# A change to a kernel

A Trainium2 kernel in raw Bass. Each change is traced through the code before it is run; then its result is given, and at the end why.

## The inputs

From the reference program:

~~~python
D_MODEL = 1024
BATCH = 1
SEQ = 256
DEPTH = 2
GRID_W = 64
NA_HEADS = 8
NA_HEAD_DIM = 64
NA_WIDTH = NA_HEADS * NA_HEAD_DIM
NA_ROWS = 8
NA_COLS = 16
Q_BLOCK_COLS = 16
KEY_BAND_COLS = Q_BLOCK_COLS + NA_COLS
N_COL_BLOCKS = GRID_W // Q_BLOCK_COLS
F_GROUPS = 4
F_GROUP_DIM = 128
F_WIDTH = F_GROUPS * F_GROUP_DIM
IN_COLS = 3 * NA_WIDTH + F_WIDTH + 2 * D_MODEL
D_FF = 2816
RMS_EPS = 1e-6
D_MIX = D_MODEL
N_MIXERS = 4
D_GROUP = D_MIX // N_MIXERS
MLA_HEADS = 4
MLA_Q_RANK = D_MODEL // 4
MLA_KV_RANK = D_MODEL // 8
MLA_NOPE = 64
MLA_ROPE = 32
MLA_V = D_GROUP // MLA_HEADS
ROPE_THETA = 10000.0
CONV_WIDTH = 3
CONV_CH = D_GROUP
POOL_WINDOWS = (2, 4, 8, 16)
POOL_GROUPS = len(POOL_WINDOWS)
POOL_CH = D_GROUP // POOL_GROUPS
SWA_HEADS = 4
SWA_KV_HEADS = 2
SWA_HEAD_DIM = D_GROUP // SWA_HEADS
SWA_WINDOW = 128
BLOCK = 128
D_FF_2 = -(-8 * D_MODEL // (3 * 256)) * 256
D_IN = sum(IN_SPLITS)
_drawn_inputs = setup_inputs
def setup_inputs(seed=0):
    out = dict(first_inputs(seed))
    for name, value in second_inputs(seed + 1).items():
        if name != "x":
            out[name + "_2"] = value
    return out
def setup_inputs(seed=0):
    import zlib
    import numpy as np
    out = dict(_drawn_inputs(seed))
    spreads = {}
    factors = {}
    for name, (base, spread) in spreads.items():
        noise = np.random.default_rng([zlib.crc32(name.encode()), seed]).standard_normal(out[name].shape)
        drawn = base * np.exp(spread * noise) if base else spread * noise
        out[name] = __import__('jax').numpy.asarray(drawn.astype(out[name].dtype))
    for name, factor in factors.items():
        out[name] = (out[name] * factor).astype(out[name].dtype)
    return out
~~~

## The kernel

This version passes the check below. Parts that the changes do not touch are left out, as marked.

~~~python
from contextlib import ExitStack
import numpy as np
import concourse.bass as bass
from concourse import mybir
F32 = mybir.dt.float32
F32R = mybir.dt.float32r
ACT = mybir.ActivationFunctionType
ALU = mybir.AluOpType
AX = mybir.AxisListType
P = 128
D = 1024
T = 256
TT = T // P
# ... lines 14 to 19 stand in the diff
BANK = 512
UNIT = 4 * BANK
SLOTS = 3
GRID_W, NA_H, NA_D, NA_COLS = 64, 8, 64, 16
GRID_H = T // GRID_W
RPB_R, RPB_C = 15, 31
NA_SCALE = NA_D ** -0.5
NA_DR = 2 * GRID_H - 1
# ... lines 28 to 95 left out
    return out
class Signals:
# ... lines 98 to 105 stand in the diff
        self.gain_m_landed = sem("gain_m_landed")
        self.gain_f_landed = sem("gain_f_landed")
# ... lines 108 to 116 left out
        self.x_written0 = sem("x_written0")
# ... lines 118 to 126 left out
        self.ffn_t0_done = sem("ffn_t0_done")
# ... lines 128 to 133 left out
        self.mixa_t0_done = sem("mixa_t0_done")
# ... lines 135 to 160 left out
        self.mixb_t0_done = sem("mixb_t0_done")
# ... lines 162 to 195 left out
        self.mla_scores = sem("mla_scores")
# ... lines 197 to 219 left out
def build(nc, a, out):
    with ExitStack() as ctx:
# ... lines 222 to 224 left out
            return ctx.enter_context(nc.psum_tensor(name, [P, BANK], F32))
        s = Signals(lambda name: ctx.enter_context(nc.semaphore(name)))
# ... lines 227 to 233 stand in the diff
        x = sb("x", [P, TT, D])
        xn = sb("xn", [P, TT, D])
# ... lines 236 to 239 left out
        gain_a = sb("gain_a", [P, D])
        gain_m = sb("gain_m", [P, D])
        gain_f = sb("gain_f", [P, D])
# ... lines 243 to 262 left out
        squared = area(12288, D)
        gate = area(0, TT, 2 * D)
        q_nat, k_nat = area(4096, TT, BANK), area(5120, TT, BANK)
# ... lines 266 to 270 left out
        oTh, oTl, fTh, fTl = bTh[:, 0:4, :], bTl[:, 0:4, :], bTh[:, 4:8, :], bTl[:, 4:8, :]
# ... lines 272 to 300 left out
        pg = [[psum(f"pg{i}{t}") for t in range(TT)] for i in range(2)]
        acc = [psum(f"acc{i}") for i in range(4)]
# ... lines 303 to 328 left out
        def _(sp):
            def dram(t, offset, *dims):
                return bass.AP(tensor=a[t].tensor, offset=offset, ap=[list(d) for d in dims])
            def load(slot, rnd, pieces):
                sp.wait_ge(s.w_lo_ready, unit(slot, rnd) + 1)
                assert len(pieces) == 2
                for dst, src in pieces:
                    sp.dma_start(dst, src).then_inc(raw_landed[slot], 16)
            def rows(name, offset, pitch, slot, at, k, n):
                dst = raw[:, slot, at:at + k * n].rearrange("p (k n) -> p k n", k=k)
                return dst, dram(name, offset, (pitch, P), (pitch * P, k), (1, n))
            def broadcast(dst, name, offset, n, sem):
                sp.dma_start(dst, dram(name, offset, (0, P), (1, n))).then_inc(sem, 16)
            def block_units(name, l, pitch, width, col, n, first, rnd):
                for half in range(2):
                    i = first + half
                    at = l * (D * pitch) + half * (4 * P * pitch) + col
                    load(i % SLOTS, rnd + i // SLOTS,
                         [rows(name, at + 2 * u * P * pitch, pitch, i % SLOTS, 2 * u * n, 2, n) for u in range(2)])
            def ffn(w_in, w_out, l, rnd, breaks=((0, None),)):
                def gate_up(slots, rnds, j):
                    for half in range(2):
                        at = l * (D * 2 * F) + half * (4 * P * 2 * F) + j * FB
                        dst = raw[:, slots[half], :].rearrange("p (k n) -> p k n", k=4)
                        load(slots[half], rnds[half],
                             [(dst[:, :, u * FB:(u + 1) * FB], dram(w_in, at + u * F, (2 * F, P), (2 * F * P, 4), (1, FB)))
                              for u in range(2)])
                def down(slot, r, j):
                    at = l * (F * D) + j * (FB * D)
                    load(slot, r, [rows(w_out, at + k * P * D, D, slot, k * D, 1, D) for k in range(2)])
                gate_up((0, 1), (rnd, rnd), 0)
                for (begin, other), (end, _) in zip(breaks, (*breaks[1:], (STEPS - 1, None))):
                    if other:
                        other()
                    with sp.Fori(begin, end) as j:
# ... lines 364 to 366 left out
            with sp.Fori(0, DEPTH) as l:
                (r1, _, _, _), (r2, _, _, _) = ffn_stages_a(l)
                sp.wait_ge(s.xn_ready1, 8 * l + 1)
                def gain():
                    broadcast(gain_a[:, :], "ffn1_norm", l * D, D, s.gain_a_landed)
                def gains():
                    broadcast(gain_m[:, :], "mix_norm", l * D, D, s.gain_m_landed)
                    broadcast(gain_f[:, :], "ffn2_norm", l * D, D, s.gain_f_landed)
                    sp.dma_start(consts_a[:, :], a["consts_a"]).then_inc(s.consts_a_landed, 16)
                def gate_biases():
                    for t in range(TT):
                        broadcast(gate[:, t, :], "mix_gate_bias", l * 2 * D, 2 * D, s.gate_bias_landed)
                def attention_bias():
                    sp.wait_ge(s.rpb_spread, 16 * DEPTH * NA_DR)
                    for t in range(TT):
                        for r in range(2):
                            first = GRID_H - 1 - (2 * t + r)
                            src = bass.AP(tensor=spread.tensor,
                                          offset=l * (GRID_W * NA_H * NA_DR * GRID_W) + first * GRID_W,
                                          ap=[[NA_H * NA_DR * GRID_W, GRID_W], [NA_DR * GRID_W, NA_H], [1, T]])
                            sp.dma_start(bias[GRID_W * r:GRID_W * (r + 1), t, :, :], src).then_inc(s.bias_landed, 16)
                ffn("ffn1_w_in", "ffn1_w_out", l, r1, ((0, gain), (2, gains), (4, gate_biases), (6, attention_bias)))
# ... lines 389 to 391 left out
                for i, name in ((16, "f_w_out"), (17, "f_w_out"), (18, "na_w_out"), (19, "na_w_out")):
                    n = i % 2
                    load(i % SLOTS, rm + i // SLOTS,
                         [rows(name, l * (BANK * D) + 2 * u * P * D + n * BANK, D, i % SLOTS, 2 * u * BANK, 2, BANK)
                          for u in range(2)])
                for n in range(2):
                    block_units("mix_w_o", l, D, 0, n * BANK, BANK, 20 + 2 * n, rm)
                ffn("ffn2_w_in", "ffn2_w_out", l, r2)
            sp.wait_ge(s.xn_ready1, 8 * DEPTH - 1)
            broadcast(gain_m[:, :], "final_norm", 0, D, s.gain_m_landed)
            sp.dma_start(consts_b[:, 0:CB_COLS], a["consts_b"]).then_inc(s.consts_b_landed, 16)
            with sp.Fori(0, DEPTH) as l:
                rm, _, _ = mixb_stage(l)
                sp.wait_ge(s.xn_ready1, 8 * DEPTH + 6 * l + 1)
                broadcast(gain_a[:, :], "attn_norm_2", l * D, D, s.gain_a_landed)
                block_units("w_in_2", l, B_IN, 0, 0, C_COLS, 0, rm)
                broadcast(gain_f[:, :], "ffn_norm_2", l * D, D, s.gain_f_landed)
# ... lines 409 to 417 left out
                block_units("w_in_2", l, B_IN, 0, 928, BANK, 6, rm)
# ... lines 419 to 425 stand in the diff
                    slot, at = (11 + i) % SLOTS, (2 * l + 1 - i // 2) * (4 * P * D) + (i % 2) * BANK
                    load(slot, rm + (11 + i) // SLOTS,
                         [rows("w_o_2", at + 2 * u * P * D, D, slot, 2 * u * BANK, 2, BANK) for u in range(2)])
                rf, _, _, _ = ffn_stage_b(l)
                ffn("w_gate_up_2", "w_down_2", l, rf)
            sp.wait_ge(s.xn_ready1, 8 * DEPTH + 6 * DEPTH - 1)
            broadcast(gain_m[:, :], "final_norm_2", 0, D, s.gain_m_landed)
            last_round = B_START + DEPTH * B_ROUNDS - 1
            for slot in range(2):
                sp.wait_ge(s.w_lo_ready, unit(slot, last_round) + 4)
                sp.sem_inc(raw_landed[slot], 32)
            for t in range(TT):
                sp.wait_ge(s.final_done, t + 1)
                sp.dma_start(out[0, tok(t), :], xn[:, t, :]).then_inc(s.out_stored, 16)
            sp.wait_ge(s.out_stored, 16 * TT)
        @block.gpsimd
        def _(pool):
# ... lines 443 to 449 left out
            def rsqrt(mean, sums, result, n, ready, ms_sem, out_sem, count):
                pool.wait_ge(ready, count)
                pool.tensor_tensor(sums, mean, eps[:, 0:n], ALU.add).then_inc(ms_sem, 1)
                pool.wait_ge(ms_sem, count)
# ... lines 454 to 496 left out
        def _(act_e):
            def spread_table():
                rpb = a["na_rpb"].tensor
                with nc.allow_non_contiguous_dma(reason="rows of 64 keys"):
                    for l in range(DEPTH):
                        for dr in range(NA_DR):
                            row = (l * NA_H * RPB_R + (dr + 8 - GRID_H)) * RPB_C + RPB_C // 2
                            src = bass.AP(tensor=rpb, offset=row, ap=[[RPB_R * RPB_C, NA_H], [-1, GRID_W], [1, GRID_W]])
                            act_e.dma_start(spread[l, :, :, dr * GRID_W:(dr + 1) * GRID_W].rearrange("q h k -> h q k"), src).then_inc(s.rpb_spread, 16)
            def refill(slot, rnd):
                u = unit(slot, rnd)
                act_e.wait_ge(s.unit_done, u + 1)
# ... lines 509 to 515 stand in the diff
                                 accum_out=ss[:, t:t + 1]).then_inc(s.sq_ready, 1)
            def transposed_hi(t, o):
# ... lines 518 to 520 left out
                                     ACT.Copy).then_inc(s.xT_hi_ready, 1)
            def begin(rnd, n, o):
# ... lines 523 to 531 stand in the diff
                def silu(t, par):
                    act_e.activation(sg[:, t, :], pg[par][t][:, 0:FB], ACT.Silu, scale=rstd[:, t:t + 1]).then_inc(s.silu_ready, 1)
                act_e.wait_ge(s.ffn_t0_done, STEPS * f + 1)
                silu(0, 0)
                refill(0, rnd + 1)
                act_e.wait_ge(s.unit_done, unit(1, rnd) + 4)
                silu(1, 0)
                def product_hi(j, par):
                    act_e.wait_ge(s.actT_tr, STEPS * f + j + 1)
                    act_e.activation(bTh[:, 2 * par:2 * par + 2, :], pg[par][0][:, :].rearrange("p (c n) -> p c n", c=2),
                                     ACT.Copy).then_inc(s.actT_hi, 1)
                with act_e.Fori(0, (STEPS - 1) // 2) as jj:
                    for par in range(2):
                        j = 2 * jj + par
                        product_hi(j, par)
                        refill(1, rnd + j + 1)
                        act_e.wait_ge(s.ffn_t0_done, STEPS * f + j + 2)
                        silu(0, 1 - par)
                        refill(2, rnd + j + 1)
                        act_e.wait_ge(s.unit_done, unit(0, rnd + j + 1) + 4)
                        silu(1, 1 - par)
                        refill(0, rnd + j + 2)
# ... lines 554 to 556 left out
            def mixer_a(l):
                rnd, r, o = mixa_stage(l)
                begin(rnd, r, o)
                def refills(*units):
                    for i in units:
                        refill(i % SLOTS, rnd + i // SLOTS)
                def block_done(b, t):
                    if t == 0:
                        act_e.wait_ge(s.mixa_t0_done, 14 * l + b + 1)
                    else:
                        act_e.wait_ge(s.unit_done, unit(0, rnd) + 2 * b + 1 + 4)
                for b, (dst, sem) in enumerate(((q_nat, s.qk_sb), (k_nat, s.qk_sb), (v_nat, s.v_sb))):
# ... lines 569 to 578 left out
                def sigmoid(g, t):
                    act_e.wait_ge(s.gate_added, 8 * l + 2 * g + t + 1)
# ... lines 581 to 587 stand in the diff
                    if 1 <= i <= 8:
                        probs_T(i - 1)
# ... lines 590 to 606 left out
                    if i == 8:
                        for g in range(3):
                            for t in range(TT):
# ... lines 610 to 616 stand in the diff
                refills(20, 21)
                transposed_hi(0, o + 1)
                transposed_hi(1, o + 1)
                refills(22, 23, 24)
            def mixer_b(l):
                rnd, r, o = mixb_stage(l)
                begin(rnd, r, o)
                def refills(*units):
                    for i in units:
                        refill(i % SLOTS, rnd + i // SLOTS)
                def done(b, i, t):
                    if t == 0:
                        act_e.wait_ge(s.mixb_t0_done, 8 * l + b + 1)
# ... lines 630 to 641 left out
                    copy(sw_nat[:, t, :], pg[1][t][:, :], s.sw_sb, rstd[:, t:t + 1])
                sw_copy(0)
# ... lines 644 to 652 stand in the diff
                    act_e.activation(mk[:, t, :].rearrange("p (h c) -> p h c", h=MLA_H)[:, :, 0:NOPE], heads[:, :, 0:NOPE], ACT.Copy)
                    copy(mv[:, t, :].rearrange("p (h c) -> p h c", h=MLA_H), heads[:, :, NOPE:], s.knope_sb)
# ... lines 655 to 689 left out
                def group_square(n, g, t, ready, count):
                    act_e.wait_ge(ready, count)
# ... lines 692 to 697 left out
                def pair_hi(k, t):
                    half = 1 - k
                    act_e.wait_ge(s.tr_done, 4 * (o + 1) + 2 * k + t + 1)
                    act_e.activation(xTh[:, 4 * half:4 * half + 4, tok(t)], pair_bank(t)[:, :].rearrange("p (c n) -> p c n", c=4),
# ... lines 702 to 729 left out
                refills(12)
                mla_exp(2)
# ... lines 732 to 740 stand in the diff
                refills(14)
                pair_hi(1, 0)
# ... lines 743 to 749 stand in the diff
            with act_e.Fori(0, DEPTH) as l:
                for m, (rnd, f, n, o) in enumerate(ffn_stages_a(l)):
# ... lines 752 to 762 left out
        @block.vector
        def _(v):
            def refill(slot, rnd):
                v.wait_ge(s.w_hi_ready, unit(slot, rnd) + 1)
                v.tensor_tensor(wlo[:, slot, :], raw[:, slot, :], f32(whi[:, slot, :]), ALU.subtract).then_inc(s.w_lo_ready, 1)
            def operand(n, t, gain, landed, count, halves=(0, 1)):
# ... lines 769 to 775 stand in the diff
                    v.wait_ge(s.xT_hi_ready, 4 * o + 2 * t + b + 1)
                    part = slice(4 * b, 4 * b + 4)
                    v.tensor_tensor(xTl[:, part, tok(t)], pg[b][t][:, :].rearrange("p (c n) -> p c n", c=4),
                                    f32(xTh[:, part, tok(t)]), ALU.subtract).then_inc(s.xT_lo_ready, 1)
            def residual(t, n, bank, factor):
                part = x[:, t, n * BANK:(n + 1) * BANK]
                v.scalar_tensor_tensor(part, bank[:, :], factor, part, ALU.mult, ALU.add).then_inc(x_written[t], 1)
            def begin(rnd, n, o, gain):
                if gain:
                    operand(n, 0, *gain)
# ... lines 786 to 793 stand in the diff
                def product(t, par, j):
                    v.wait_ge(s.silu_ready, 2 * STEPS * f + 2 * j + t + 1)
                    v.scalar_tensor_tensor(act[:, t, :], pg[par][t][:, FB:2 * FB], rstd[:, t:t + 1], sg[:, t, :],
                                           ALU.mult, ALU.mult).then_inc(s.act_ready, 1)
                product(0, 0, 0)
                refill(0, rnd + 1)
                product(1, 0, 0)
                def product_lo(j, par):
                    v.wait_ge(s.actT_hi, STEPS * f + j + 1)
                    part = slice(2 * par, 2 * par + 2)
                    v.tensor_tensor(bTl[:, part, :], pg[par][0][:, :].rearrange("p (c n) -> p c n", c=2),
                                    f32(bTh[:, part, :]), ALU.subtract).then_inc(s.actT_lo, 1)
                with v.Fori(0, (STEPS - 1) // 2) as jj:
                    for par in range(2):
                        j = 2 * jj + par
                        product_lo(j, par)
                        refill(1, rnd + j + 1)
                        product(0, 1 - par, j + 1)
                        refill(2, rnd + j + 1)
                        product(1, 1 - par, j + 1)
                        refill(0, rnd + j + 2)
                product_lo(STEPS - 1, 0)
                def add(t, n2):
                    if t == 1 and n2 == 1:
                        v.wait_ge(s.unit_done, unit(2, rnd + STEPS - 1) + 4)
                    else:
                        v.wait_ge(s.ffn_sum_done, 3 * f + 2 * t + n2 + 1)
                    residual(t, n2, acc[2 * t + n2], factor)
                if not next_gain:
                    for t in range(TT):
                        for n2 in range(2):
                            add(t, n2)
                    return
                for n2 in range(2):
                    add(0, n2)
                    operand(n + 1, 0, *next_gain, halves=(n2,))
                add(1, 0)
                operand(n + 1, 1, *next_gain, halves=(0,))
                transposed_lo(0, o + 1, halves=(0,))
                refill(1, rnd + STEPS)
                transposed_lo(0, o + 1, halves=(1,))
                add(1, 1)
                operand(n + 1, 1, *next_gain, halves=(1,))
            def mixer_a(l, next_gain):
                rnd, r, o = mixa_stage(l)
                begin(rnd, r, o, None)
                def refills(*units):
                    for i in units:
                        refill(i % SLOTS, rnd + i // SLOTS)
                def done(b, i, t):
                    if t == 0:
                        v.wait_ge(s.mixa_t0_done, 14 * l + b + 1)
# ... lines 846 to 848 left out
                def heads_T(n, dst, t, bank):
                    v.wait_ge(s.qkT_tr, 4 * l + n + 1)
                    v.tensor_copy(dst[:, :, tok(t)], bank[:, :].rearrange("p (c n) -> p c n", c=4)).then_inc(s.qkT_sb, 1)
                for n, dst in enumerate((qT, kT)):
                    for t in range(TT):
                        heads_T(2 * n + t, dst, t, acc[2 * n + t])
# ... lines 855 to 870 left out
                def normalise(t):
                    v.wait_ge(s.na_exp, 8 * l + 4 * t + 4)
                    v.reciprocal(na_inv[:, t, :], na_sum[:, t, :]).then_inc(s.na_rinv, 1)
                    v.wait_ge(s.na_rinv, 2 * l + t + 1)
                    v.wait_ge(s.na_o_done, 8 * l + 4 * t + 4)
                    v.tensor_tensor(o_nat[:, t, :].rearrange("p (h c) -> p h c", h=NA_H),
# ... lines 877 to 887 stand in the diff
                        g = (i - 2) // 2
                        v.wait_ge(s.fT_hi, 4 * l + g + 1)
                        v.tensor_tensor(fTl[:, g, :], acc[1][:, 0:T], f32(fTh[:, g, :]), ALU.subtract).then_inc(s.fT_lo, 1)
                def mixed(n, t, g, bank):
                    return gate[:, t, g * D + n * BANK:g * D + (n + 1) * BANK]
# ... lines 893 to 897 left out
                def from_attention(n, t):
                    done(10 + n, 18 + n, t)
                    part = mixed(n, t, 0, None)
                    v.tensor_tensor(part, acc[(1, 3, 0, 2)[2 * n + t]][:, :], part, ALU.mult).then_inc(s.mix_na_ready, 1)
                    v.wait_ge(s.mix_na_ready, 4 * l + 2 * n + t + 1)
# ... lines 903 to 910 stand in the diff
                for t in range(TT):
                    v.wait_ge(s.oT_hi, 2 * l + t + 1)
                    v.tensor_tensor(oTl[:, :, tok(t)], acc[2 * t][:, :].rearrange("p (c n) -> p c n", c=4),
                                    f32(oTh[:, :, tok(t)]), ALU.subtract).then_inc(s.oT_lo, 1)
                from_fourier(1, 0)
                from_fourier(1, 1)
# ... lines 917 to 927 stand in the diff
                residual(0, 0, acc[0], 1.0)
                operand(r + 1, 0, *next_gain, halves=(0,))
                refills(23)
                done(12, 21, 1)
                residual(1, 0, acc[2], 1.0)
                operand(r + 1, 1, *next_gain, halves=(0,))
                refills(24)
                done(13, 23, 0)
                residual(0, 1, acc[1], 1.0)
                operand(r + 1, 0, *next_gain, halves=(1,))
                transposed_lo(0, o + 2)
                refills(25)
                done(13, 23, 1)
                residual(1, 1, acc[3], 1.0)
                operand(r + 1, 1, *next_gain, halves=(1,))
            def mixer_b(l, next_gain):
                rnd, r, o = mixb_stage(l)
                begin(rnd, r, o, (gain_a, s.gain_a_landed, 16 * (DEPTH + l) + 16))
                def refills(*units):
                    for i in units:
                        refill(i % SLOTS, rnd + i // SLOTS)
                def done(b, i, t):
                    if t == 0:
                        v.wait_ge(s.mixb_t0_done, 8 * l + b + 1)
                    else:
# ... lines 953 to 965 stand in the diff
                                    f32(cTh[:, :, tok(t)]), ALU.subtract).then_inc(s.cT_lo, 1)
# ... lines 967 to 994 left out
                def mla_max(i):
                    n, keys, h0, t = units_b[i]
                    v.wait_ge(s.mla_scores, 3 * l + i + 1)
# ... lines 998 to 1037 left out
                def pair_lo(k, t):
                    half = 1 - k
                    part = slice(4 * half, 4 * half + 4)
# ... lines 1041 to 1069 left out
                refills(12)
                conv_in(1)
# ... lines 1072 to 1080 stand in the diff
                scale_pair(1)
                refills(14)
                pair_lo(1, 0)
                pair_lo(1, 1)
                for n in range(2):
                    for t in range(TT):
# ... lines 1087 to 1096 stand in the diff
                    v.wait_ge(s.rstd_ready, 2 * n + t + 1)
                    v.scalar_tensor_tensor(dst[:, t, :], x[:, t, :], rstd[:, t:t + 1], gain_m[:, :], ALU.mult, ALU.mult)\
                        .then_inc(sems[t], step)
            v.sem_inc(s.w_lo_ready, SLOTS)
# ... lines 1101 to 1109 stand in the diff
                mixer_a(l, (gain_f, s.gain_f_landed, 16 * l + 16))
                ffn(*second, 0.5)
            final(6, 16 * (DEPTH + 1), x, x_written, 2)
# ... lines 1113 to 1117 left out
        def _(pe):
            def product(dst, pairs, first=True, last=True):
                for i, (xh, xl, wh, wl) in enumerate(pairs):
                    pe.matmul(dst, xh, wh, start=first and i == 0, stop=False)
# ... lines 1122 to 1126 left out
            def transposes(t, b, o):
                pe.wait_ge(xn_ready[t], 2 * o + b + 2)
                for c in range(4):
                    at = (4 * b + c) * P
                    tr = pe.transpose(pg[b][t][:, c * P:(c + 1) * P], xn[:, t, at:at + P], ident[:, :])
                tr.then_inc(s.tr_done, 1)
# ... lines 1133 to 1136 left out
            def half_block(t, half, slot, rnd, n, bank, amid=None, first=0):
                if t == 0:
                    split_ready(slot, rnd)
                for k0 in range(0, 4, 2):
                    if k0 and amid:
                        amid()
# ... lines 1143 to 1154 stand in the diff
                        mm.then_inc(t0_sem, 1)
            def first_block(slots, rnds, n, banks, t0_sem, o):
                operand_ready(0, 0, o)
                half_block(0, 0, slots[0], rnds[0], n, banks[0])
                transposes(1, 0, o)
                operand_ready(0, 1, o)
                half_block(0, 1, slots[1], rnds[1], n, banks[0], amid=lambda: transposes(1, 1, o)).then_inc(t0_sem, 1)
                for half in range(2):
                    operand_ready(1, half, o)
                    half_block(1, half, slots[half], rnds[half], n, banks[1]).then_inc(s.unit_done, 1)
            def first_tile(o):
                for b in range(2):
                    transposes(0, b, o)
            def ffn(rnd, f, n, o, alone):
                if alone[0]:
                    first_tile(o)
                first_block((0, 1), (rnd, rnd), BANK, pg[0], s.ffn_t0_done, o)
                def turn(j, par):
                    pe.wait_ge(s.act_ready, 2 * STEPS * f + 2 * j + 2)
                    for t in range(TT):
                        for c in range(2):
                            tr = pe.transpose(pg[par][0][:, c * T + t * P:c * T + (t + 1) * P], act[:, t, c * P:(c + 1) * P], ident[:, :])
                    tr.then_inc(s.actT_tr, 1)
                def added(t, par, slot, n2, k, first, last):
                    return product(acc[2 * t + n2][:, :], [(bTh[:, 2 * par + k, tok(t)], bTl[:, 2 * par + k, tok(t)],
                                                            *weights(slot, k * D + n2 * BANK, BANK))], first=first, last=last)
                def down(j, par, slot, r, first):
                    pe.wait_ge(s.actT_lo, STEPS * f + j + 1)
                    split_ready(slot, r)
                    for t in range(TT):
                        for k in range(2):
                            for n2 in range(2):
                                mm = added(t, par, slot, n2, k, first and k == 0, False)
                        if t == 0:
                            turn(j + 1, 1 - par)
                    mm.then_inc(s.unit_done, 1)
                def last_down(slot, r):
                    pe.wait_ge(s.actT_lo, STEPS * f + STEPS)
                    split_ready(slot, r)
                    for t in range(TT):
                        for n2 in range(2):
                            for k in range(2):
                                mm = added(t, 0, slot, n2, k, False, k == 1)
                            if t == 0 or n2 == 0:
                                mm.then_inc(s.ffn_sum_done, 1)
                            if t == 1:
                                if n2 == 1:
# ... lines 1202 to 1211 stand in the diff
                step(STEPS - 2, 1)
                last_down(2, rnd + STEPS - 1)
            def mixer_a(l):
# ... lines 1215 to 1222 stand in the diff
                    for t in range(TT):
                        pe.wait_ge(s.qk_sb, 4 * l + 2 * n + t + 1)
                        for c in range(4):
# ... lines 1226 to 1232 stand in the diff
                    if i >= 1:
                        pe.wait_ge(s.na_biased, 8 * l + i)
# ... lines 1235 to 1275 left out
                for i in range(10):
                    b, t = 3 + i // 2, i % 2
                    sl, rn = slots(2 * b)
# ... lines 1279 to 1284 left out
                    for half in range(2):
                        mm = half_block(t, half, sl[half], rn[half], BANK, pg[b % 2][t])
                        if t == 1:
                            mm.then_inc(s.unit_done, 1)
                    if t == 0:
                        mm.then_inc(s.mixa_t0_done, 1)
# ... lines 1291 to 1293 left out
                        attend(i - 2)
                    if 1 <= i <= 8:
# ... lines 1296 to 1304 stand in the diff
                def attention_T(t):
                    pe.wait_ge(s.na_o_sb, 2 * l + t + 1)
# ... lines 1307 to 1325 stand in the diff
                    return ((i % SLOTS, (i + 1) % SLOTS), (rnd + i // SLOTS, rnd + (i + 1) // SLOTS))
                first_tile(o)
                first_block(*slots(0), C_COLS, pg[0], s.mixb_t0_done, o)
                def latents_T():
                    for t in range(TT):
                        pe.wait_ge(s.cn_ready, 2 * l + t + 1)
# ... lines 1332 to 1338 stand in the diff
                for t in range(TT):
                    mm = product(acc[t][:, 0:nq], [(cTh[:, k, tok(t)], cTl[:, k, tok(t)], *weights(1, k * nq, nq)) for k in range(2)])
                    mm.then_inc(s.mixb_t0_done if t == 0 else s.unit_done, 1)
                split_ready(2, rnd + 1)
                for t in range(TT):
                    mm = product(acc[2 + t][:, :], [(cTh[:, 2, tok(t)], cTl[:, 2, tok(t)], *weights(2, 0, BANK))])
                    mm.then_inc(s.mixb_t0_done if t == 0 else s.unit_done, 1)
# ... lines 1346 to 1370 left out
                def mla_scores(i):
                    n, keys, h0, t = units_b[i]
                    if i == 0:
                        pe.wait_ge(s.mlaT_q_sb, 2 * l + 2)
                        pe.wait_ge(s.mlaT_k_sb, 2 * l + 2)
                    else:
                        pe.wait_ge(s.mla_biased, 3 * l + i)
                    for e in range(n):
                        mm = pe.matmul(acc[0][:, e * keys:(e + 1) * keys], mqT[0:MLA_D, h0 + e, tok(t)],
                                       mkT[0:MLA_D, h0 + e, 0:keys], start=True, stop=True)
                    mm.then_inc(s.mla_scores, 1)
# ... lines 1382 to 1420 left out
                def mla_heads_T():
                    for src, banks in ((mq, (acc[0], acc[2])), (mk, pg[1])):
                        if src is mk:
                            pe.wait_ge(s.krot_ready, 2 * l + 2)
                        for t in range(TT):
                            for h in range(MLA_H):
                                tr = pe.transpose(banks[t][0:MLA_D, h * P:(h + 1) * P], src[:, t, h * MLA_D:(h + 1) * MLA_D], ident[:, :])
# ... lines 1428 to 1458 left out
                for i in range(8):
                    b, t, half = i // 4, (i // 2) % 2, i % 2
                    u = (6, 9)[b] + half
                    mm = half_block(t, half, u % SLOTS, rnd + u // SLOTS, BANK, pg[b][t], sw_operands if i == 0 else None)
                    if t == 1:
                        mm.then_inc(s.unit_done, 1)
                    elif half == 1:
                        mm.then_inc(s.mixb_t0_done, 1)
                    if i == 0:
                        sw_heads_T()
                    if i == 1:
# ... lines 1470 to 1478 stand in the diff
                        sw_scores(2)
                    if i == 4:
                        mla_probs_T(0)
                        mla_scores(1)
# ... lines 1483 to 1488 left out
                    if i == 6:
                        sw_attend(2)
                        mla_probs_T(1)
                        mla_scores(2)
# ... lines 1493 to 1496 left out
                def pair_T(k, t):
                    half = 1 - k
# ... lines 1499 to 1502 left out
                    for c in range(4):
                        at = (4 * half + c) * P
                        tr = pe.transpose(pair_bank(t)[:, c * P:(c + 1) * P], xn[:, t, at:at + P], ident[:, :])
                    tr.then_inc(s.tr_done, 1)
                def project(i, t, amid=None):
# ... lines 1508 to 1510 left out
                    mm = half_block(t, 1 - k, u % SLOTS, rnd + u // SLOTS, BANK, out_b[n][t], amid, first=1)
                    if t == 1:
                        mm.then_inc(s.unit_done, 1)
                    elif k == 1:
                        mm.then_inc(s.mixb_t0_done, 1)
# ... lines 1516 to 1528 left out
            pe.sem_inc(s.unit_done, SLOTS)
            pe.wait_ge(s.ident_ready, 1)
            with pe.Fori(0, DEPTH) as l:
                first, second = ffn_stages_a(l)
                ffn(*first, alone=(True, False))
# ... lines 1534 to 1541 left out
def kernel(**inputs):
# ... lines 1543 to 1549 left out
    out = nc.dram_tensor("out", (1, T, D), F32, kind="ExternalOutput").ap()
# ... lines 1551 to 1553 left out
~~~

## The check

Each version is built for the chip and then run in the instruction-level simulator with its race detector on. The run must end, and the outputs must be finite and agree with the reference within bounds. A version can fail by a data race, a semaphore race, a deadlock, NaN or inf, wrong values, a read of memory that it has not written, or a refusal by the build. The simulator fills memory that was never written with NaN and refuses most reads of bytes that still belong to an earlier tile.

## Change 1, to the kernel above

~~~diff
--- before.py
+++ after.py
@@ -14,6 +14,7 @@
 KC = D // P
 DEPTH = 2
 EPS = 1e-6
+LOADED = 16
 F = 2816
 FB = 256
 STEPS = F // FB
@@ -98,8 +99,6 @@
     def __init__(self, sem):
         self.consts_a_landed = sem("consts_a_landed")
         self.consts_b_landed = sem("consts_b_landed")
-        self.x_landed0 = sem("x_landed0")
-        self.x_landed1 = sem("x_landed1")
         self.rpb_spread = sem("rpb_spread")
         self.bias_landed = sem("bias_landed")
         self.gain_a_landed = sem("gain_a_landed")
@@ -227,7 +226,6 @@
         raw_landed = [ctx.enter_context(nc.semaphore(f"raw_landed{i}")) for i in range(SLOTS)]
         x_written = [s.x_written0, s.x_written1]
         xn_ready = [s.xn_ready0, s.xn_ready1]
-        x_landed = [s.x_landed0, s.x_landed1]
         raw = sb("raw", [P, SLOTS, UNIT])
         whi = sb("whi", [P, SLOTS, UNIT], F32R)
         wlo = sb("wlo", [P, SLOTS, UNIT], F32R)
@@ -419,7 +417,7 @@
                 load(8 % SLOTS, rm + 2, [
                     (raw[0:PC, 2, u * 2 * PC:(u + 1) * 2 * PC].rearrange("p (g n) -> p g n", g=2),
                      dram("pool_w_2", l * (4 * PC * PC) + u * 2 * PC * PC, (PC, PC), (PC * PC, 2), (1, PC))) for u in range(2)])
-                sp.wait_ge(x_written[1], 16)
+                sp.wait_ge(x_written[1], LOADED + 14)
                 broadcast(gain_m[:, :], "mix_norm_2", l * D, D, s.gain_m_landed)
                 block_units("w_in_2", l, B_IN, 0, 416, BANK, 9, rm)
                 for i in range(4):
@@ -509,7 +507,7 @@
                 act_e.wait_ge(raw_landed[slot], 32 * (rnd + 1))
                 act_e.activation(whi[:, slot, :], raw[:, slot, :], ACT.Copy).then_inc(s.w_hi_ready, 1)
             def squares(n, t):
-                act_e.wait_ge(x_written[t], 2 * n + 2)
+                act_e.wait_ge(x_written[t], LOADED + 2 * n)
                 if t == 1:
                     act_e.wait_ge(s.sq_ready, 2 * n + 1)
                 act_e.activation(squared, x[:, t, :], ACT.Square, scale=D ** -0.5,
@@ -523,9 +521,9 @@
                 refill(1, rnd)
                 transposed_hi(0, o)
                 squares(n, 0)
+                refill(2, rnd)
                 transposed_hi(1, o)
                 squares(n, 1)
-                refill(2, rnd)
                 act_e.wait_ge(s.rstd_ready, 2 * n + 2)
             def ffn(rnd, f, n, o):
                 begin(rnd, n, o)
@@ -581,7 +579,8 @@
                     part = gate[:, t, g * BANK:(g + 1) * BANK]
                     act_e.activation(part, part, ACT.Sigmoid).then_inc(s.gate_sig, 1)
                 for i in range(10):
-                    refills(i + 8)
+                    if i < 9:
+                        refills(i + 8)
                     if i < 2:
                         block_done(3, i)
                         copy(uf[:, i, :], pg[1][i][:, :], s.uf_sb, rstd[:, i:i + 1])
@@ -610,7 +609,7 @@
                                 sigmoid(g, t)
                 for t in range(TT):
                     sigmoid(3, t)
-                refills(18, 19)
+                refills(17, 18, 19)
                 for t in range(TT):
                     act_e.wait_ge(s.oT_tr, 2 * l + t + 1)
                     copy(oTh[:, :, tok(t)], acc[2 * t][:, :].rearrange("p (c n) -> p c n", c=4), s.oT_hi)
@@ -644,9 +643,8 @@
                 for t in range(TT):
                     act_e.wait_ge(s.cT_tr, 2 * l + t + 1)
                     copy(cTh[:, :, tok(t)], acc[t][:, 0:3 * P].rearrange("p (c n) -> p c n", c=3), s.cT_hi)
-                refills(5)
+                refills(5, 6)
                 sw_copy(1)
-                refills(6)
                 for t in range(TT):
                     done(3, 5, t)
                     heads = acc[2 + t][:, :].rearrange("p (h c) -> p h c", h=MLA_H)
@@ -732,9 +730,9 @@
                 out_gate_copy(1)
                 mla_probs_T(2)
                 group_square(4, 0, 0, s.mla_o_sb, 2 * l + 1)
-                refills(13)
                 pair_hi(0, 0)
                 pair_hi(0, 1)
+                refills(13)
                 group_square(5, 0, 1, s.mla_o_sb, 2 * l + 2)
                 group_square(6, 1, 0, s.conv_sb, l + 1)
                 group_square(7, 1, 1, s.conv_sb, l + 1)
@@ -743,7 +741,7 @@
                 pair_hi(1, 1)
                 refills(15)
             for t in range(TT):
-                act_e.dma_start(x[:, t, :], bass.AP(tensor=a["x"].tensor, offset=t * P * D, ap=[[D, P], [1, D]])).then_inc(x_landed[t], 16)
+                act_e.dma_start(x[:, t, :], bass.AP(tensor=a["x"].tensor, offset=t * P * D, ap=[[D, P], [1, D]])).then_inc(x_written[t], LOADED)
                 if t == 0:
                     refill(0, 0)
             spread_table()
@@ -769,7 +767,7 @@
                 v.wait_ge(landed, count)
                 for b in halves:
                     part = slice(b * BANK, (b + 1) * BANK)
-                    v.wait_ge(x_written[t], 2 * n + b + 1)
+                    v.wait_ge(x_written[t], LOADED + 2 * n + b - 1)
                     v.tensor_tensor(xn[:, t, part], x[:, t, part], gain[:, part], ALU.mult).then_inc(xn_ready[t], 1)
             def transposed_lo(t, o, halves=(0, 1)):
                 for b in halves:
@@ -786,8 +784,10 @@
                     transposed_lo(0, o)
                     refill(1, rnd)
                     operand(n, 1, *gain)
+                    refill(2, rnd)
                 transposed_lo(1, o)
-                refill(2, rnd)
+                if not gain:
+                    refill(2, rnd)
                 v.wait_ge(s.rstd_ready, 2 * n + 2)
             def ffn(rnd, f, n, o, factor, gain=None, next_gain=None):
                 begin(rnd, n, o, gain)
@@ -877,11 +877,12 @@
                                     acc[3][:, :].rearrange("p (h c) -> p h c", h=NA_H),
                                     na_inv[:, t, :].unsqueeze(2).to_broadcast([P, NA_H, NA_D]), ALU.mult).then_inc(s.na_o_sb, 1)
                 for i in range(10):
-                    refills(i + 8)
+                    if i == 6:
+                        normalise(0)
+                    if i < 9:
+                        refills(i + 8)
                     if i >= 2:
                         add_gate_bias((i - 2) // 2, i % 2)
-                    if i == 6:
-                        normalise(0)
                     if i < 8:
                         softmax_max(i)
                     if i >= 2 and i % 2 == 1:
@@ -903,8 +904,8 @@
                     v.wait_ge(s.mix_f_ready, 4 * l + 4)
                     full = xn[:, t, n * BANK:(n + 1) * BANK]
                     v.tensor_tensor(full, full, part, ALU.add).then_inc(xn_ready[t], 1)
-                refills(18)
                 normalise(1)
+                refills(17, 18)
                 from_fourier(0, 0)
                 from_fourier(0, 1)
                 refills(19)
@@ -917,11 +918,11 @@
                 refills(20)
                 from_attention(0, 0)
                 from_attention(0, 1)
-                refills(21)
                 from_attention(1, 0)
                 transposed_lo(0, o + 1, halves=(0,))
+                refills(21)
+                transposed_lo(0, o + 1, halves=(1,))
                 from_attention(1, 1)
-                transposed_lo(0, o + 1, halves=(1,))
                 transposed_lo(1, o + 1)
                 refills(22)
                 done(12, 21, 0)
@@ -953,13 +954,14 @@
                         v.wait_ge(s.unit_done, unit(0, rnd) + i + 4)
                 v.wait_ge(s.small_landed, 80 * l + 80)
                 v.wait_ge(s.consts_b_landed, 16)
-                for t in range(TT):
-                    refills(3 + t)
+                refills(3)
+                for t in range(TT):
                     v.wait_ge(s.c_rstd, 2 * l + t + 1)
                     for i, (c0, c1) in enumerate(((0, QR), (QR, QR + KVR))):
                         last = v.scalar_tensor_tensor(c_nat[:, t, c0:c1], c_nat[:, t, c0:c1], c_r[:, t, i:i + 1], small[:, c0:c1],
                                                       ALU.mult, ALU.mult)
                     last.then_inc(s.cn_ready, 1)
+                refills(4)
                 for t in range(TT):
                     v.wait_ge(s.cT_hi, 2 * l + t + 1)
                     v.tensor_tensor(cTl[:, :, tok(t)], acc[t][:, 0:3 * P].rearrange("p (c n) -> p c n", c=3),
@@ -1072,9 +1074,9 @@
                 v.wait_ge(s.gain_m_landed, 16 * (DEPTH + 1) + 16 * l + 16)
                 scale_pair(0)
                 mla_out(1)
-                refills(13)
                 pair_lo(0, 0)
                 pair_lo(0, 1)
+                refills(13)
                 v.wait_ge(s.conv_done, l + 1)
                 v.tensor_tensor(y[:, :, GD:2 * GD], pg[1][1][:, :].rearrange("p (t c) -> p t c", t=TT), out_gate[:, :, :],
                                 ALU.mult).then_inc(s.conv_sb, 1)
@@ -1087,10 +1089,12 @@
                         done(6 + n, 13 + n, t)
                         residual(t, n, out_b[n][t], 1.0)
                         operand(r + 1, t, *next_gain, halves=(n,))
+                        if t == 0 and n == 0:
+                            refills(15)
                         if t == 0 and n == 1:
-                            transposed_lo(0, o + 2)
-                        if n == 0:
-                            refills(15 + t)
+                            transposed_lo(0, o + 2, halves=(0,))
+                            refills(16)
+                            transposed_lo(0, o + 2, halves=(1,))
             def final(n, count, dst, sems, step):
                 v.wait_ge(s.gain_m_landed, count)
                 for t in range(TT):
@@ -1101,9 +1105,6 @@
             for t in range(TT):
                 v.sem_inc(xn_ready[t], 1)
             refill(0, 0)
-            for t in range(TT):
-                v.wait_ge(x_landed[t], 16)
-                v.sem_inc(x_written[t], 2)
             with v.Fori(0, DEPTH) as l:
                 (first, second) = ffn_stages_a(l)
                 ffn(*first, 0.5, gain=(gain_a, s.gain_a_landed, 16 * l + 16), next_gain=(gain_m, s.gain_m_landed, 16 * l + 16))
@@ -1143,12 +1144,12 @@
                     pairs = [(xTh[:, 4 * half + k, tok(t)], xTl[:, 4 * half + k, tok(t)], *weights(slot, k * n, n)) for k in (k0, k0 + 1)]
                     mm = product(bank[:, 0:n], pairs, first=half == first and k0 == 0, last=half != first and k0 == 2)
                 return mm
-            def full_block(slots, rnds, n, banks, t0_sem, between=None, before=(1, 1)):
+            def full_block(slots, rnds, n, banks, t0_sem, before=None, amid=None):
                 for t in range(TT):
                     for half in range(2):
-                        if between and (t, half) == before:
-                            between()
-                        mm = half_block(t, half, slots[half], rnds[half], n, banks[t])
+                        if before and (t, half) in before:
+                            before[t, half]()
+                        mm = half_block(t, half, slots[half], rnds[half], n, banks[t], (amid or {}).get((t, half)))
                         if t == 1:
                             mm.then_inc(s.unit_done, 1)
                     if t == 0:
@@ -1202,10 +1203,10 @@
                                     mm.then_inc(s.unit_done, 1)
                                 if not alone[1]:
                                     transposes(0, n2, o + 1)
-                def step(j, par, between=None, first=False):
-                    full_block((2, 0), (rnd + j, rnd + j + 1), BANK, pg[1 - par], s.ffn_t0_done, between, (0, 1))
+                def step(j, par, amid=None, first=False):
+                    full_block((2, 0), (rnd + j, rnd + j + 1), BANK, pg[1 - par], s.ffn_t0_done, amid=amid)
                     down(j, par, 1, rnd + j + 1, first)
-                step(0, 0, lambda: turn(0, 0), first=True)
+                step(0, 0, {(0, 1): lambda: turn(0, 0)}, first=True)
                 with pe.Fori(0, (STEPS - 3) // 2) as jj:
                     step(2 * jj + 1, 1)
                     step(2 * jj + 2, 0)
@@ -1215,8 +1216,8 @@
                 rnd, r, o = mixa_stage(l)
                 def slots(i):
                     return ((i % SLOTS, (i + 1) % SLOTS), (rnd + i // SLOTS, rnd + (i + 1) // SLOTS))
-                def in_block(b, between=None):
-                    full_block(*slots(2 * b), BANK, pg[b % 2], s.mixa_t0_done, between)
+                def in_block(b, before=None):
+                    full_block(*slots(2 * b), BANK, pg[b % 2], s.mixa_t0_done, before)
                 first_block(*slots(0), BANK, pg[0], s.mixa_t0_done, o)
                 in_block(1)
                 def heads_T(src, n):
@@ -1226,7 +1227,7 @@
                             tr = pe.transpose(acc[2 * n + t][:, c * P:(c + 1) * P], src[:, t, c * P:(c + 1) * P], ident[:, :])
                         tr.then_inc(s.qkT_tr, 1)
                 heads_T(q_nat, 0)
-                in_block(2, lambda: heads_T(k_nat, 1))
+                in_block(2, {(1, 1): lambda: heads_T(k_nat, 1)})
                 def scores(i):
                     t, hp = i // 4, i % 4
                     rows = slice(64 * (hp % 2), 64 * (hp % 2) + 64)
@@ -1296,9 +1297,11 @@
                         probs_T(i - 1)
                     if i >= 2:
                         (dft_positions, dft_channels)[i % 2]((i - 2) // 2)
-                def out_projection(i, idx, src_h, src_l, banks):
+                def out_projection(i, idx, src_h, src_l, banks, between=None):
                     split_ready(i % SLOTS, rnd + i // SLOTS)
                     for t in range(TT):
+                        if t == 1 and between:
+                            between()
                         mm = product(banks[t][:, :], [(src_h[:, k, tok(t)], src_l[:, k, tok(t)], *weights(i % SLOTS, k * BANK, BANK))
                                                       for k in range(4)])
                         mm.then_inc(s.mixa_t0_done if t == 0 else s.unit_done, 1)
@@ -1307,19 +1310,19 @@
                     for c in range(4):
                         tr = pe.transpose(acc[2 * t][:, c * P:(c + 1) * P], o_nat[:, t, c * P:(c + 1) * P], ident[:, :])
                     tr.then_inc(s.oT_tr, 1)
+                attention_T(0)
                 pe.wait_ge(s.fT_lo, 4 * l + 4)
                 pe.wait_ge(s.gate_added, 8 * l + 6)
                 out_projection(16, 8, fTh, fTl, pg[0])
-                attention_T(0)
                 attention_T(1)
                 pe.wait_ge(s.gate_added, 8 * l + 8)
                 out_projection(17, 9, fTh, fTl, pg[1])
                 pe.wait_ge(s.oT_lo, 2 * l + 2)
                 out_projection(18, 10, oTh, oTl, (acc[1], acc[3]))
-                out_projection(19, 11, oTh, oTl, (acc[0], acc[2]))
-                first_tile(o + 1)
+                out_projection(19, 11, oTh, oTl, (acc[0], acc[2]), lambda: transposes(0, 0, o + 1))
+                transposes(0, 1, o + 1)
                 first_block(*slots(20), BANK, (acc[0], acc[2]), s.mixa_t0_done, o + 1)
-                full_block(*slots(22), BANK, (acc[1], acc[3]), s.mixa_t0_done, lambda: first_tile(o + 2))
+                full_block(*slots(22), BANK, (acc[1], acc[3]), s.mixa_t0_done, {(1, 1): lambda: first_tile(o + 2)})
             def mixer_b(l):
                 rnd, r, o = mixb_stage(l)
                 def slots(i):
@@ -1332,7 +1335,7 @@
                         for c in range(3):
                             tr = pe.transpose(acc[t][:, c * P:(c + 1) * P], c_nat[:, t, c * P:(c + 1) * P], ident[:, :])
                         tr.then_inc(s.cT_tr, 1)
-                full_block(*slots(2), BANK, pg[1], s.mixb_t0_done, latents_T, (1, 0))
+                full_block(*slots(2), BANK, pg[1], s.mixb_t0_done, {(1, 0): latents_T})
                 pe.wait_ge(s.cT_lo, 2 * l + 2)
                 split_ready(1, rnd + 1)
                 nq = MLA_H * MLA_D
@@ -1470,9 +1473,9 @@
                         sw_scores(0)
                         mla_heads_T()
                     if i == 2:
+                        mla_scores(0)
                         sw_probs_T(0)
                         sw_scores(1)
-                        mla_scores(0)
                     if i == 3:
                         sw_attend(0)
                         sw_probs_T(1)
~~~

### Trace

1. Hunks in order.
 - `LOADED = 16` is added; `x_landed0/1` and their list go.
 - SP's wait on `x_written[1]` goes from 16 to 30.
 - ACT `squares` waits for `LOADED + 2 * n`; ACT `begin` moves `refill(2)` ahead of `transposed_hi(1)`.
 - ACT `mixer_a`: unit 17 leaves the loop and joins 18, 19.
 - ACT `mixer_b`: unit 6 moves ahead of `sw_copy(1)`, unit 13 behind `pair_hi(0, *)`.
 - The x loads increment `x_written[t]` by 16.
 - Vector: `operand` waits for `LOADED + 2n + b - 1`; refills 2, 17, 18, 21, 4, 13, 15, 16 move; `normalise` moves; the landing waits and `sem_inc(…, 2)` go.
 - PE: `full_block` takes dictionaries; the first `turn` goes mid-half; `attention_T(0)` precedes projection 16; `transposes(0, 0)` goes inside projection 19; `mla_scores(0)` precedes `sw_probs_T(0)`.

2. Counts of `x_written`. Formerly the base was 2, with one increment per residual half. Now the base is 16, so every threshold should rise by 14. `squares`: 2n+2 becomes 2n+16. `operand`: 2n+b+1 becomes 2n+b+15. SP: 16 becomes 30. Stage A has six residual stages, 16+12 = 28, and `final(6, …, x_written, 2)` gives 30, so SP's wait still means the first final has been written. For n=7, `squares` asks 30; for a middle n=3, half 1, `operand` asks 22. All agree.

3. Who orders the first read of x? For n=0, b=0 vector waits for 15, and the DMA increment is 16. The Trainium skill's DMA page says an HWDGE transfer reaches the full count in single steps, so 15 does not prove that all data landed. With 128 partitions k is 16, and one engine's share could still be outstanding on silicon. In a check that posts `.then_inc(…, 16)` as one completion event, 15 can be met only by that event, as no vector increment exists yet. The b=1 read waits for 16, and ACT's `squares` waits for 16. Vector's first residual increment follows its own wait for 16, so DMA and vector increments to this semaphore are ordered. The semaphore is also zero at its first DMA use. Whether the simulator splits the increment is not shown; this stays open as the main risk.

4. Does early `refill(2)` lock up? Unit u on ACT needs units up to u-3 done. In `begin`, unit 3rnd+2 needs unit 3rnd-1, the previous stage's last. For an FFN with `alone[1]` false, `last_down` increments `unit_done` before its final `transposes(0, 1, o + 1)`, and ACT has already consumed that in `transposed_hi(0, o)`. With `gain`, vector does operand 0, lo 0, refill 1, operand 1, refill 2, lo 1. ACT's hi for unit 2 stands behind `squares(n, 0)`, whose x is present. SP issues `gain()` before unit 2. For mixer B the unit 2 load is in lines left out. Without `gain`, the vector order is unchanged. No printed cycle.

5. Mixer A loop. Old refills are 8 to 17, new 8 to 16, then 17. PE uses units 6,7 at b=3, 10,11 at i=5 and 14,15 at b=7; nothing needs 17 before `out_projection(17, …)`. ACT's 17 needs unit 14, 18 needs 15, 19 needs 16. Projection 16 needs `fT_lo` 4 and `gate_added` 6, both from vector's loop. ACT's last sigmoids need `gate_added` 8, given at i=9. Each chain ends.

6. `normalise(0)` at i=6 now precedes refill 14 and `add_gate_bias(2, 0)`. It needs four attends; `attend(3)` is PE's i=5, using units 10, 11 and no gate sum from i=6. `normalise(1)` precedes 17 and 18; `attend(7)` is PE's i=9 with units 14, 15. It cannot be waiting for 17.

7. Does early `attention_T(0)` overwrite acc[0]? It follows `attend(7)` and the last DFT. The printed reads put attention output in acc[3] and the Fourier result in acc[1]. If acc[0] held scores, its reader precedes the exponentials and the transposed probabilities that PE has waited on; if it held transposed probabilities, ACT's copy precedes `attend`. The exact bank lines are left out, but neither use leaves a reader behind. o_nat tile 0 is guarded by `na_o_sb`, 2l+1. ACT then reads acc[0], and projection 19 returns to it only after `oT_lo`, 2l+2.

8. Projection 19 with `transposes(0, 0, o + 1)` between tiles. PE waits for `xn_ready[0]` ≥ 2(o+1)+2, given by `from_attention(0, 0)`. Vector reaches it after refill 20, which needs unit 17, already done; ACT's 21 needs 18, also done. So the wait is satisfiable. The destination pg[0][0] held projection 16's tile 0, read by `from_fourier(0, 0)` earlier on vector. The next transpose, into pg[1][0], waits for `from_attention(1, 0)`, which needs acc[0] from projection 19 tile 0, whose increment comes before `between`. Vector then does lo half 0, refill 21, lo half 1, `from_attention(1, 1)`. Half 1 of lo needs PE's second transpose and ACT, neither waiting for `from_attention(1, 1)`. `first_block` writes acc[0] after `from_attention(1, 0)`, and acc[2] only after `transposes(1, 1)` has waited for `from_attention(1, 1)`. The order of transposes stays 0,0; 0,1; 1,0; 1,1, so `tr_done` numbering holds.

9. First `turn(0, 0)` at `amid` of (0,1): the open group is in pg[1][0], the transposes go to pg[0][0]. Different banks, so the skill's `has_written` clearing by bank does not touch the group. `act_ready` 2 comes from vector's two products, neither needing this block. The dictionaries for `latents_T`, `heads_T` and `first_tile` give the same positions as before; `(amid or {})` handles None.

10. Mixer B. Vector now makes both `cn_ready` counts before lo 4; PE needs 4 only after the latents are transposed and `cT_lo` waited on. ACT unit 6 needs unit 3, finished without `sw_copy(1)`. Unit 13 needs unit 10, and `pair_hi(0, *)` depends on `scale_pair(0)` and transposes for units 11, 12, not on 13. At the tail, unit 16 needs unit 13, complete after the n=0 pass; lo half 0 and half 1 straddle it, and PE's first half needs only slot 0.

11. `mla_scores(0)` before `sw_probs_T(0)`. At i=1 `mla_heads_T` put mq in acc[0] and acc[2], mk in pg[1]. `mla_scores(0)` waits for `mlaT_q_sb` and `mlaT_k_sb`, 2l+2 each, from copies of those transposes. Could a copy stand behind the handling of `sw_probs_T(0)` on its engine? Those copy lines are left out, so the order cannot be read; SWA probabilities also wait on an exponential issued on ACT. The printed waits show no such edge. acc[0] is drained by the q wait.

12. Weighing. No printed cycle or unguarded bank appears. The riskiest access is vector's first read of x behind a wait of 15; the single 16 increment closes it if it is posted whole. Second is the swap in step 11, where a hidden order could deadlock. The forecast is a pass, with a data race as the first alternative.

Verdict before the run: it passes the check (chance of passing: 66 in 100).

### Result

The version failed with a semaphore race.

~~~text
SemaphoreRace: DVE (I-2661) waits for semaphore $116 x_written0 >= 15, which can be met part-way through Activation (I-1379) (incremented it to 16): on hardware the wait may pass before all of it has landed.
~~~

## Trying a fix

Step 3 found it: `operand` at n = 0, b = 0 asks `x_written0` for 15, and the ACT-issued load adds 16. A repair needs 16 there. Printed calls with both halves occur only in `begin`, where `LOADED + 2 * n` is due; `halves[-1]` gives that and keeps single-half counts.

~~~diff
--- before.py
+++ after.py
@@ -768,5 +768,5 @@
                 for b in halves:
                     part = slice(b * BANK, (b + 1) * BANK)
-                    v.wait_ge(x_written[t], LOADED + 2 * n + b - 1)
+                    v.wait_ge(x_written[t], LOADED + 2 * n + halves[-1] - 1)
                     v.tensor_tensor(xn[:, t, part], x[:, t, part], gain[:, part], ALU.mult).then_inc(xn_ready[t], 1)
             def transposed_lo(t, o, halves=(0, 1)):
~~~

Both tiles now wait for 16 before the first read, so vector's later increments follow the whole load. At later calls from `begin`, the previous stage has likely already added both halves on vector, so the higher count should not block. Single-half calls keep their thresholds. The left-out bank and copy lines behind the moved PE work could still hide a second fault, so a pass is likely but not certain. Chance of passing: 77 in 100.

The patched version passed the check.

The patched code makes both tiles wait for 16 at n = 0, and the run shows that nothing else blocks or races in the check; the patched version was not run on a chip. The patch cures the fault. At later calls from `begin`, half 0 also waits for the last write of the other half, which the vector engine issued earlier in its own order, so the higher count adds no wait on another engine. No other printed place needs mending, and the change is otherwise kept whole.

## Why change 1 failed

The deciding rule is in the message and in the Trainium skill's DMA page: only the full 16 means that all data landed. Before the change, vector waited for `x_landed[t]` ≥ 16 and then did `sem_inc(x_written[t], 2)`, so its half-0 threshold of 1 was met only by an increment that followed the whole load. With 128 partitions 16 engines each add 1, so one engine's partitions may still be stale, and a chip could multiply stale x (not run). Tile 1 had the same threshold.

The trace in hindsight. Step 3 went wrong. It computed the 15, cited the per-engine counting, and then held that "15 can be met only by that event" if the check "posts `.then_inc(…, 16)` as one completion event". That posting had no support, as the step itself noted when it left the point open. The skill's DMA page says that an intermediate value does not tell which bytes have landed, and the check counts a semaphore race as a failure, so the step already held the finding.

Step 2 closed with "All agree" after testing n = 3 half 1 and n = 7, but not n = 0 half 0. Adding 14 to each threshold is right for the later counts. It is wrong where the old threshold 1 sat inside a single increment of 2 and the new one sits inside a DMA's increment.

Step 1 also lists the vector refill 15 among those that move, but the diff leaves it behind the same `operand` call, at t = 0 and n = 0; this slip has no part in the failure.

Step 12 repeated the condition ("if it is posted whole") and forecast a pass on it. The deadlock doubt of step 11 is no fault that the check finds: the patched version keeps `mla_scores(0)` ahead of `sw_probs_T(0)`.

To carry over. When a DMA completion is merged into a semaphore that also counts compute steps, evaluate every threshold at the first trip. A wait that guards the DMA's data must be one that can be met only once all 16 have been counted, whatever other increments the semaphore can hold by then. A constant shift does not ensure this: here it left one threshold at 15.
